# A change to a kernel

A Trainium2 kernel in Tile for eight cores. Each change is traced through the code before it is run; then its result is given, and at the end why.

## The inputs

From the reference program:

~~~python
D_MODEL = 1024
BATCH = 1
SEQ = 256
DEPTH = 2
GRID_W = 64
CTX_LEN = 256
EPS = 1e-6
N_MOD = 9
MIX_W = D_MODEL
POOL_W = MIX_W // 4
GLA_W = MIX_W // 4
ATT_W = MIX_W // 4
FNET_W = MIX_W - POOL_W - GLA_W - ATT_W
POOL_WINDOWS = (2, 4, 8, 16)
POOL_GW = POOL_W // len(POOL_WINDOWS)
GLA_HEADS = 4
GLA_DV = GLA_W // GLA_HEADS
GLA_DK = GLA_DV // 2
GLA_RANK = 16
GLA_TAU = 16.0
GLA_CHUNK = 64
ATT_HD = 64
ATT_QH = ATT_W // ATT_HD
ATT_KVH = 2
ATT_GROUP = ATT_QH // ATT_KVH
ROPE_FREQS = ATT_HD // 4
ROPE_THETA = 10000.0
Q_BLOCK = 128
FNET_HEADS = 4
FNET_HD = FNET_W // FNET_HEADS
D_FF = 2816
PROJ_SIZES = (POOL_W,
              GLA_HEADS * GLA_DK, GLA_HEADS * GLA_DK, GLA_W, GLA_RANK, GLA_RANK, GLA_W,
              ATT_QH * ATT_HD, ATT_KVH * ATT_HD, ATT_KVH * ATT_HD,
              FNET_W)
D_IN = sum(PROJ_SIZES)
kernel_name = 'hybrid_parallel_group_diffusion_block'
_drawn_inputs = setup_float32
def setup_float32(seed: int = 0) -> dict:
    key = jax.random.key(0)
    ks = jax.random.split(key, 24)
    f32 = jnp.float32
    L, D = DEPTH, D_MODEL
    def nrm(k, shape, s):
        return jax.random.normal(k, shape, f32) * s
    return {
        'x': nrm(ks[0], (BATCH, SEQ, D), 1.0),
        'c': nrm(ks[1], (BATCH, D), 1.0),
        'ctx': nrm(ks[2], (BATCH, CTX_LEN, D), 1.0),
        'c_ctx': nrm(ks[3], (D,), 1.0),
        'w_mod': nrm(ks[4], (L, D, N_MOD * D), 0.5 * D ** -0.5),
        'b_mod': nrm(ks[5], (L, N_MOD * D), 0.01),
        'norm_g': 1.0 + nrm(ks[6], (L, 3, D), 0.02),
        'ffn_wg': nrm(ks[7], (L, 2, D, D_FF), D ** -0.5),
        'ffn_wu': nrm(ks[8], (L, 2, D, D_FF), D ** -0.5),
        'ffn_wd': nrm(ks[9], (L, 2, D_FF, D), D_FF ** -0.5),
        'w_in': nrm(ks[10], (L, D, D_IN), D ** -0.5),
        'w_out': nrm(ks[11], (L, MIX_W, D), MIX_W ** -0.5),
        'pool_w': nrm(ks[12], (L, len(POOL_WINDOWS), POOL_GW, POOL_GW), POOL_GW ** -0.5),
        'pool_scale': 1.0 + nrm(ks[13], (L, POOL_W), 0.1),
        'gla_wa': nrm(ks[14], (L, 2, GLA_RANK, GLA_HEADS * GLA_DK), GLA_RANK ** -0.5),
        'gla_ba': nrm(ks[15], (L, 2, GLA_HEADS * GLA_DK), 0.1),
        'gla_norm': 1.0 + nrm(ks[16], (L, GLA_DV), 0.02),
        'att_qnorm': 1.0 + nrm(ks[17], (L, ATT_HD), 0.02),
        'att_knorm': 1.0 + nrm(ks[18], (L, ATT_HD), 0.02),
        'fnet_w': nrm(ks[19], (L, FNET_W, FNET_W), FNET_W ** -0.5),
        'final_norm': 1.0 + nrm(ks[20], (D,), 0.02),
    }
def setup_float32(seed=0):
    import zlib
    import numpy as np
    out = dict(_drawn_inputs(seed))
    spreads = {}
    factors = {'b_mod': 4.073,
     'norm_g': 5.725,
     'pool_scale': 2.929,
     'gla_ba': 8.0,
     'gla_norm': 8.0,
     'att_qnorm': 8.0,
     'att_knorm': 8.0,
     'final_norm': 2.955}
    for name, (base, spread) in spreads.items():
        noise = np.random.default_rng([zlib.crc32(name.encode()), seed]).standard_normal(out[name].shape)
        drawn = base * np.exp(spread * noise) if base else spread * noise
        out[name] = __import__('jax').numpy.asarray(drawn.astype(out[name].dtype))
    for name, factor in factors.items():
        out[name] = (out[name] * factor).astype(out[name].dtype)
    return out
def setup_inputs():
    return {k: jnp.asarray(v).astype(jnp.bfloat16) for k, v in setup_float32(0).items()}
~~~

## The kernel

This version passes the check below. Parts that the changes do not touch are left out, as marked.

~~~python
import heapq
import ml_dtypes
import numpy as np
from concourse import bass, mybir
from concourse.kernels.custom_comms.mesh import tile_mesh_einops_device
BF = mybir.dt.bfloat16
HF = mybir.dt.float16
HS = 64.0
F32 = mybir.dt.float32
I32 = mybir.dt.int32
ACT = mybir.ActivationFunctionType
ALU = mybir.AluOpType
AX = mybir.AxisListType
GROUPS = [list(range(8))]
EPS = 1e-6
EPS_HI = float(np.float32(EPS).astype(ml_dtypes.bfloat16))
EPS_LO = EPS - EPS_HI
ALLC = ("core_a", "core_b", "hbm")
FT = [(0, 128), (128, 128), (256, 96)]
STREAMS = ("C", "L")
def input_shard_spec():
    return {
        "x": (None, ALLC, None),
        "ctx": (None, ALLC, None),
        "ffn_wg": (None, None, None, ALLC),
        "ffn_wu": (None, None, None, ALLC),
        "ffn_wd": (None, None, ALLC, None),
    }
def _constants():
# ... lines 30 to 39 left out
    for w in (2, 4, 8, 16):
        lo = np.clip(n - w // 2, 0, 256)
        hi = np.clip(n + w - w // 2, 0, 256)
        p = ((n[None, :] >= lo[:, None]) & (n[None, :] < hi[:, None])) / (hi - lo)[:, None]
        pools.append((p - np.eye(256)).T)
    out["pool"] = np.stack(pools)
    j = np.arange(128)[:, None]
    i = np.arange(128)[None, :]
    same64, same32 = j // 64 == i // 64, j // 32 == i // 32
    mask = np.zeros((128, 2, 2, 128))
# ... lines 50 to 70 left out
    tot = np.zeros((128, 4))
    tot[:, 0:2] = j // 64 == np.arange(2)[None, :]
    tot[:, 2:4] = j // 64 == 1 - np.arange(2)[None, :]
    out["dec"] = np.concatenate([dec.reshape(128, -1), tot], 1) / 16
    sel = np.zeros((2, 128, 2, 128))
# ... lines 76 to 80 left out
    half[0, :, 0] = half[1, :, 1] = 1.0
    res = {k: np.ascontiguousarray(v.astype(np.float16 if k in ("dec", "sel") else ml_dtypes.bfloat16)) for k, v in out.items()}
    res["half"] = np.ascontiguousarray(half.reshape(256, 2).astype(np.float32))
    return res
def _constants32():
    tok = np.arange(256)
    freqs = 10000.0 ** (-np.arange(16) / 16)
    ang = np.stack([(tok // 64)[:, None] * freqs, (tok % 64)[:, None] * freqs], 1)
    cos, sin = np.cos(ang), np.sin(ang)
    tc_ = np.stack([cos, cos], 2).reshape(256, 64)
# ... lines 91 to 97 left out
def kernel(tc, ins, outs, dbg=None):
# ... lines 99 to 103 left out
    with tc.sbuf_pool(name="cst", bufs=1) as cp, \
# ... lines 105 to 107 left out
        def const(shape, dt, name):
            return cp.tile(shape, dt, name=name)
        def bank(dt=F32, cols=512, parts=128):
            return pp.tile([parts, cols], dt, name="bank", tag="bank", bufs=8)
        def wtile(shape, name, bufs=2, dt=BF):
            return wp.tile(shape, dt, name=name, tag=name, bufs=bufs)
        def act(shape, dt, name, bufs=1):
            return ap.tile(shape, dt, name=name, tag=name, bufs=bufs)
        def dump(name, ap_):
            if dbg is not None:
                dbg(nc, name, ap_)
        stage = const([72, 128], BF, "stage")
# ... lines 120 to 126 left out
        identh = const([128, 128], HF, "identh")
        nc.gpsimd.tensor_copy(identh[:], identb[:])
        wmods = []
        for l, lo, n in ((0, 0, 3), (0, 3072, 6), (1, 0, 3), (1, 3072, 6)):
            wmods.append([l, lo, n, None])
        def wm_tile(k):
            l, lo, n, _ = wmods[k]
            wmods[k][3] = cp.tile([128, 8, n * 128], BF, name=f"wmod{k}", tag=f"wmod{k % 2}", bufs=1)
            return wmods[k][3]
        def wm_src(k):
            l, lo, n, _ = wmods[k]
            return ins["w_mod"][l, :, bass.ds(pid * (n * 128) + lo, n * 128)].rearrange("(c p) n -> p c n", p=128)
# ... lines 139 to 142 left out
        nc.sync.dma_start(out=stage[64:72, :], in_=ins["final_norm"][:].rearrange("(a b) -> a b", b=128))
        last_pe, held = [None], [None]
        def mm(*args, **kw):
            last_pe[0] = nc.tensor.matmul(*args, **kw)
            return last_pe[0]
        def ld(out, in_):
            i = nc.sync.dma_start(out=out, in_=in_)
            if held[0] is not None:
                tc.add_manual_dep(i.ins, held[0].ins.name,
                                  mybir.DependencyInfo(mybir.DependencyClass.Sync, mybir.DependencyReason.DATA), reason="pace")
        def load_wmod(k):
            t, src = wm_tile(k), wm_src(k)
            n = 2 if wmods[k][2] == 3 else 4
            for h in range(n):
                w = 8 // n
                ld(out=t[:, w * h:w * h + w, :], in_=src[:, w * h:w * h + w, :])
                yield
        ffnw = {}
        def load_ffn(l, j):
            g = wtile([128, 8, 352], "wg", 2)
            u = wtile([128, 8, 352], "wu", 2)
            d = wtile([128, 3, 1024], "wd", 2)
            ffnw[l, j] = [g, u, d]
            for t, name in ((g, "ffn_wg"), (u, "ffn_wu")):
                src = ins[name][l, j].rearrange("(c p) n -> p c n", p=128)
                for h in range(2):
                    ld(out=t[:, 4 * h:4 * h + 4, :], in_=src[:, 4 * h:4 * h + 4, :])
                    yield
            ld(out=d[:, 0:2, :], in_=ins["ffn_wd"][l, j, 0:256, :].rearrange("(c p) n -> p c n", p=128))
            yield
            ld(out=d[0:96, 2, :], in_=ins["ffn_wd"][l, j, 256:352, :])
            yield
# ... lines 175 to 177 left out
        c32 = const([128, 256 + 8 + 128], F32, "c32")
        nc.gpsimd.dma_start(out=c32[:], in_=const32[:])
        rope = c32[:, 0:256].rearrange("p (s t d) -> p s t d", s=2, t=2)
        vec = c32[:, 256:264]
# ... lines 182 to 184 left out
        def load_mix(l):
# ... lines 186 to 208 left out
            def cols(dst, lo, n):
                ld(out=dst, in_=w_in[:, bass.ds(lo, n) if not isinstance(lo, int) else slice(lo, lo + n)]
                                  .rearrange("(c p) n -> p c n", p=128))
            cols(wc[:, :, 0:32], 768, 32)
# ... lines 213 to 228 left out
            wo = wtile([128, 1024], "wo")
            nc.gpsimd.memset(wo[32:64, :], 0.0)
            wo2 = wtile([64, 1024], "wo2")
            w_out = ins["w_out"][l]
# ... lines 233 to 246 left out
        def prep_mix(l):
            m = mixw[l]
            gf = act([128, 2, 64], F32, "gf", 1)
            nc.scalar.mul(gf[:, 0, :], m["gq"][:, 0, :], 0.125)
            nc.scalar.mul(gf[:, 1, :], m["gq"][:, 1, :], 1.0)
            tcos = wtile([128, 2, 2, 64], "tcos", dt=F32)
            tsin = wtile([128, 2, 2, 64], "tsin", dt=F32)
            for qk in range(2):
                nc.gpsimd.tensor_tensor(tcos[:, :, qk, :], rope[:, 0], gf[:, qk:qk + 1, :].broadcast_to([128, 2, 64]), op=ALU.mult)
                for hb in range(2):
                    src = gf[:, qk, :].rearrange("p (a b f) -> p a b f", a=2, b=2)[:, :, 1 - hb, :]
                    for t in range(2):
                        dst = tsin[:, t, qk, :].rearrange("p (a b f) -> p a b f", a=2, b=2)[:, :, hb, :]
                        sn = rope[:, 1, t].rearrange("p (a b f) -> p a b f", a=2, b=2)[:, :, hb, :]
                        nc.gpsimd.tensor_tensor(dst, sn, src, op=ALU.mult)
            small = wtile([128, 1], "smallf", dt=F32)
            nc.vector.tensor_copy(small[:], m["smallb"][:])
            m["small"] = small
            gfk = wtile([128, 2, 64], "gfk", dt=F32)
            nc.gpsimd.tensor_copy(gfk[:], gf[:])
            m.update(tcos=tcos, tsin=tsin, gf=gfk)
        def prep_cols(l):
            wc = mixw[l]["wc"]
            nc.gpsimd.tensor_copy(wc[:, :, 96:128], wc[:, :, 64:96])
            nc.gpsimd.tensor_copy(wc[:, :, 160:192], wc[:, :, 128:160])
        def prep_out(l):
            m = mixw[l]
            pt = bank(BF, 1024)
            for k in range(2):
                nc.tensor.transpose(pt[:, 32 * k:32 * k + 32], m["wf"][:, 128 * k:128 * k + 128], identb[0:32, 0:32])
            wft = act([128, 64], BF, "wft", 1)
            nc.vector.tensor_copy(wft[:], pt[:, 0:64])
            yield
            for n in range(2):
                pw = bank()
                for k in range(2):
                    mm(pw[96:128, :], wft[:, 32 * k:32 * k + 32], m["wof"][:, k, 512 * n:512 * n + 512],
                       start=k == 0, stop=k == 1, tile_position=(0, 96))
                nc.vector.tensor_copy(m["wo"][96:128, 512 * n:512 * n + 512], pw[96:128, :])
                yield
# ... lines 287 to 305 left out
        def first_transposes():
            px = bank(BF, 1024)
            for c in range(8):
                nc.tensor.transpose(px[:, 64 * c:64 * c + 64], xrows[:, 128 * c:128 * c + 128], identb[0:64, 0:64])
            for s, name in enumerate(STREAMS):
                x[name] = const([128, 8, 32], F32, "x" + name)
                nc.vector.tensor_copy(x[name][:], px[:, 0:512].rearrange("p (c t) -> p c t", c=8)[:, :, 32 * s:32 * s + 32])
            pn = bank(BF, 1024)
            nc.tensor.transpose(pn[:, 0:72], stage[:, :], identb[0:72, 0:72])
            nc.tensor.transpose(pn[:, 72:144], bst[:, 0, :], identb[0:72, 0:72])
            nc.tensor.transpose(pn[:, 144:216], bst[:, 1, :], identb[0:72, 0:72])
            nc.vector.tensor_copy(gains[:], pn[:, 0:216])
        def bmod(l):
            return gains[:, 72 + 72 * l:144 + 72 * l]
        mod = [const([128, 72, 2], F32, f"mod{l}") for l in range(2)]
        modd = {}
        mine_copy = [None]
        def compute_mod(k):
            l, lo, n, w = wmods[k]
            pm = bank()
            for b in range(n):
                for c in range(8):
                    mm(pm[:, 2 * b:2 * b + 2], w[:, c, 128 * b:128 * b + 128], sc[:, :, c],
                                     start=c == 0, stop=c == 7)
            mine = const([128, 2 * n], F32, f"modmine{k}")
            mine_copy[0] = nc.vector.tensor_copy(mine[:], pm[:, 0:2 * n])
            allm = const([128, 8, 2 * n], F32, f"modall{k}")
            tile_mesh_einops_device(tc, allm[:], mine[:], repeat="R p f -> S p R f", replica_groups=GROUPS, stream="M")
            wmods[k][3] = allm
        def finish_mod(k):
            l, lo, n, allm = wmods[k]
            b0 = lo // 128
            nc.vector.tensor_tensor(mod[l][:, b0:b0 + 8 * n, :], allm[:].rearrange("p r (b s) -> p (r b) s", s=2),
                                    bmod(l)[:, b0:b0 + 8 * n].unsqueeze(2).broadcast_to([128, 8 * n, 2]), op=ALU.add)
        def mods(l, j, s):
            if (l, j, s) not in modd:
                si = STREAMS.index(s)
                m = mod[l]
                a = const([128, 8], F32, f"A{l}{j}{s}")
                nc.vector.scalar_tensor_tensor(a[:], m[:, 24 * j + 8:24 * j + 16, si], 1.0,
                                               gains[:, 16 + 24 * l + 8 * j:24 + 24 * l + 8 * j], op0=ALU.add, op1=ALU.mult)
                sh = const([128, 8], F32, f"S{l}{j}{s}")
                nc.vector.tensor_copy(sh[:], m[:, 24 * j:24 * j + 8, si])
                g = const([128, 8], F32, f"G{l}{j}{s}")
                nc.vector.tensor_scalar(g[:], m[:, 24 * j + 16:24 * j + 24, si], 1.0 if j == 1 else 0.5 * HS, None, op0=ALU.mult)
                modd[l, j, s] = (a, sh, g)
            return modd[l, j, s]
        def bc_t(v8):
            return v8.unsqueeze(2).broadcast_to([128, 8, 32])
        def bc_c(v32):
            return v32.unsqueeze(1).broadcast_to([128, 8, 32])
        def norm_stats(s, T, by_act):
            xs = x[s]
            sq = act([128, 8, 32], BF, "sq" + s)
            nc.scalar.activation(sq[:], xs[:], ACT.Square)
            yield T + 0.4
            ps = bank()
            mm(ps[:, 0:32], ones2[:], epsr[:], start=True, stop=False)
            for c in range(8):
                mm(ps[:, 0:32], onesd[:], sq[:, c, :], start=False, stop=c == 7)
            v = ps[:, 0:32]
            y = act([128, 32], F32, "ny" + s)
            if by_act:
                yield T + 0.8
                nc.scalar.activation(y[:], v, ACT.Ln)
                yield T + 1.1
                nc.scalar.activation(y[:], y[:], ACT.Exp, scale=-0.5)
                yield T + 1.4
            else:
                yield T + 0.8
                h = act([128, 32], I32, "nh" + s)
                nc.vector.tensor_scalar(h[:], v.bitcast(I32), 1, None, op0=ALU.logical_shift_right)
                yield T + 1.0
                nc.vector.tensor_scalar(y[:].bitcast(I32), h[:], -1.0, 1597463007.0, op0=ALU.mult, op1=ALU.add)
                u, q = act([128, 32], F32, "nu" + s), act([128, 32], F32, "nq" + s)
                yield T + 1.2
                nc.vector.tensor_tensor(u[:], y[:], v, op=ALU.mult)
                yield T + 1.45
                nc.vector.tensor_tensor(u[:], u[:], y[:], op=ALU.mult)
                yield T + 1.7
                nc.vector.tensor_scalar(q[:], u[:], 0.375, -1.25, op0=ALU.mult, op1=ALU.add)
                yield T + 1.95
                nc.vector.tensor_tensor(u[:], u[:], q[:], op=ALU.mult)
                yield T + 2.2
                nc.vector.scalar_tensor_tensor(y[:], u[:], 1.875, y[:], op0=ALU.add, op1=ALU.mult)
                yield T + 2.4
            return y
        def bc_t(v8):
            return v8.unsqueeze(2).broadcast_to([128, 8, 32])
        def bc_c(v32):
            return v32.unsqueeze(1).broadcast_to([128, 8, 32])
        full, got, hids = {}, {}, {}
        def gather(s, h):
            full[s] = act([128, 8, 8, 32], HF, "full" + s)
            tile_mesh_einops_device(tc, full[s][:], h[:], repeat="R p c t -> S p c R t", replica_groups=GROUPS, stream=s)
        def norm_gather(s, l, j, T, by_act):
            a, sh, _ = mods(l, j, s)
            xa = act([128, 8, 32], F32, "xa" + s)
            nc.vector.tensor_tensor(xa[:], x[s][:], bc_t(a[:]), op=ALU.mult)
            r = yield from norm_stats(s, T, by_act)
            nc.vector.tensor_tensor(xa[:], xa[:], bc_c(r[:]), op=ALU.mult)
            yield T + (1.8 if by_act else 2.85)
            h = act([128, 8, 32], HF, "h" + s)
            nc.vector.tensor_tensor(h[:], xa[:], bc_t(sh[:]), op=ALU.add)
            dump(f"h{l}{j}{s}", h)
            gather(s, h)
        def scatter(s, gate, mats, T):
            part = act([128, 8, 8, 32], HF, "part" + s)
            n, early = len(mats), 3
            pds = {}
            def products(oc, ks):
                if oc not in pds:
                    pds[oc] = bank()
                for k in ks:
                    lhs, rhs = mats[k]
                    mm(pds[oc][:, 0:256], lhs(oc), rhs, start=k == 0, stop=k == n - 1)
            for oc in range(early):
                products(oc, range(n - 1))
            yield T + 0.131 * (n - 1) * early
            for oc in range(8):
                products(oc, range(n - 1, n) if oc < early else range(n))
                yield T + 0.131 * ((n - 1) * max(early, oc + 1) + oc + 1)
                src = pds[oc][:, 0:256].rearrange("p (s t) -> p s t", s=8)
                if oc % 3:
                    nc.scalar.activation(part[:, oc, :, :], src, ACT.Copy, scale=gate[:, oc:oc + 1])
                else:
                    nc.vector.tensor_scalar(part[:, oc, :, :], src, gate[:, oc:oc + 1], None, op0=ALU.mult)
            got[s] = act([128, 8, 8, 32], HF, "got" + s)
            tile_mesh_einops_device(tc, got[s][:], part[:],
                                    rearrange="R p c S t -> S p R c t", replica_groups=GROUPS, stream=s)
        def reduce_add(s, T):
            ps = bank()
            for r in range(8):
                mm(ps[:, 0:256], identh[:], got[s][:, r, :, :].rearrange("p c t -> p (c t)"), start=r == 0, stop=r == 7)
            yield T + 1.1
            xs = x[s]
            nc.vector.tensor_tensor(xs[:].rearrange("p c t -> p (c t)"), xs[:].rearrange("p c t -> p (c t)"), ps[:, 0:256], op=ALU.add)
            yield T + 1.5
        def ffn(s, l, j, T):
            wg, wu, wd = ffnw[l, j]
            hid, h = act([128, 3, 256], HF, "hid" + s), full[s]
            for f, (lo, m) in enumerate(FT):
                pg = bank()
                for g, w in ((0, wg), (1, wu)):
                    for c in range(8):
                        mm(pg[0:m, 256 * g:256 * g + 256], w[:, c, lo:lo + m], flat(h, c), start=c == 0, stop=c == 7)
                    yield T + 2.3 * f + 1.15 * g + 1.15
                sg = act([128, 256], F32, "sg" + s)
                nc.scalar.activation(sg[0:m, :], pg[0:m, 0:256], ACT.Silu)
                nc.vector.scalar_tensor_tensor(hid[0:m, f, :], sg[0:m, :], 1.0 / HS, pg[0:m, 256:512], op0=ALU.mult, op1=ALU.mult)
            yield T + 7.1
            gate = mods(l, 0 if j == 0 else 2, s)[2]
            yield from scatter(s, gate, [(lambda oc, f=f, m=m: wd[0:m, f, 128 * oc:128 * oc + 128], hid[0:m, f, :])
                                         for f, (lo, m) in enumerate(FT)], T + 7.1)
            yield T + 14.8
            yield from reduce_add(s, T + 14.8)
            dump(f"x{l}{'ac'[j]}{s}", x[s])
        def flat(h, c):
            return h[:, c, :, :].rearrange("p r t -> p (r t)")
        kt_keep, vv_keep = {}, {}
        big = {}
        for k, shp, dt in (("cn", [128, 2, 256], BF), ("sn", [128, 2, 256], BF), ("pool", [128, 2, 256], BF), ("mask", [128, 512], BF),
                           ("dec", [128, 12 * 128 + 4], HF), ("sel", [128, 256], HF), ("half", [128, 2], F32)):
            big[k] = const(shp, dt, "big_" + k)
        def load_big():
            ld(out=big["dec"][:], in_=consts["dec"][:])
            yield
            ld(out=big["mask"][:], in_=consts["mask"][:])
            ld(out=big["sel"][:], in_=consts["sel"][bass.ds(half * 128, 128), :])
            ld(out=big["half"][:], in_=consts["half"][bass.ds(half * 128, 128), :])
            yield
            ld(out=big["cn"][:], in_=consts["cn"][:].rearrange("(t p) n -> p t n", p=128))
            ld(out=big["sn"][:], in_=consts["sn"][:].rearrange("(t p) n -> p t n", p=128))
            ld(out=big["pool"][:], in_=consts["pool"][:].rearrange("h a b -> (h a) b")[bass.ds(head * 256, 256), :]
                              .rearrange("(t p) n -> p t n", p=128))
            yield
        rTs = {s: const([65, 256], HF, "rT" + s) for s in STREAMS}
        for s in STREAMS:
            nc.vector.memset(rTs[s][64:65, :], 1.0)
        ys = {s: const([128, 256], HF, "y" + s) for s in STREAMS}
        for s in STREAMS:
            nc.vector.memset(ys[s][32:64, :], 0.0)
        kz = {s: const([128, 2, 2, 64], HF, "kz" + s) for s in STREAMS}
        for s in STREAMS:
            nc.vector.memset(kz[s][:], 0.0)
        state = const([64, 9, 64], F32, "state")
        nc.vector.memset(state[:, 0, :], 0.0)
        def mix(s, l, with_out, T):
            m = mixw[l]
            wc, wt, h = m["wc"], m["wt"], full[s]
            lat = s == "L"
            def cm(dst, lo, n):
                for c in range(8):
                    mm(dst, wc[:, c, lo:lo + n], flat(h, c), start=c == 0, stop=c == 7)
            p3 = bank()
            cm(p3[0:64, 0:256], 0, 64)
            yield T + 1.32
            rT = rTs[s]
            nc.scalar.copy(rT[0:64, :], p3[0:64, 0:256])
            p2 = bank()
            cm(p2[:, 0:256], 64, 128)
            yield T + 2.52
            pz = bank()
            for t in range(2):
                mm(pz[:, 64 * t:64 * t + 64], rT[:, 128 * t:128 * t + 128], m["wa"][:], start=True, stop=True)
            yield T + 2.64
            ab = act([128, 128], F32, "ab" + s)
            nc.scalar.activation(ab[:], pz[:, 0:128], ACT.Abs)
            if with_out:
                eo = act([64, 256], F32, "eo" + s)[32:64, :]
                nc.gpsimd.tensor_scalar(eo, rT[32:64, :], -43.0, None, op0=ALU.max)
            p4 = bank()
            p4v = p4[:].rearrange("p (t n) -> p t n", t=2)
            for c in range(8):
                mm(p4v[:, 0, :], flat(h, c)[:, 0:128], wt[:, c, :], start=c == 0, stop=c == 7)
            yield T + 3.00
            nc.scalar.activation(ab[:], ab[:], ACT.Exp, scale=-1.0)
            yield T + 3.36
            nc.scalar.activation(ab[:], ab[:], ACT.Ln, bias=1.0)
            qk = act([128, 256], HF, "qk" + s)
            yield T + 3.84
            ls = act([128, 128], HF, "ls" + s)
            nc.vector.scalar_tensor_tensor(ls[:], pz[:, 0:128], 0.0, ab[:], op0=ALU.min, op1=ALU.subtract)
            nc.scalar.activation(qk[:], p2[:, 0:256], ACT.Copy, scale=vec[:, 0:1])
            yield T + 3.90
            for c in range(8):
                mm(p4v[:, 1, :], flat(h, c)[:, 128:256], wt[:, c, :], start=c == 0, stop=c == 7)
            dmat = big["dec"][:, 0:1536].rearrange("p (g l i) -> p g l i", g=4, l=3)
            dtot = big["dec"][:, 1536:1540]
            pe0, pe1 = bank(), bank()
            for lv in range(3 if with_out else 1):
                for g in (2, 3, 0, 1) if with_out else (2, 3):
                    for t in range(2):
                        lt = ls[:, 64 * t + 32 * (g % 2):64 * t + 32 * (g % 2) + 32]
                        rows = slice(32 * g, 32 * g + 32)
                        dst = pe1[rows, 128 * t:128 * t + 128] if lv == 2 else pe0[rows, 256 * lv + 128 * t:256 * lv + 128 * t + 128]
                        mm(dst, lt, dmat[:, g, lv, :], start=True, stop=True, tile_position=(0, 32 * g))
            for dd in range(2):
                for t in range(2):
                    tt = t if dd == 0 else 1 - t
                    mm(pe1[32 * dd:32 * dd + 32, 256 + 2 * tt:258 + 2 * tt], ls[:, 64 * t + 32 * dd:64 * t + 32 * dd + 32],
                       dtot[:, 2 * dd:2 * dd + 2], start=True, stop=True, tile_position=(0, 32 * dd))
            yield T + 5.28
            sq = act([128, 2, 128], F32, "asq" + s)
            nc.scalar.activation(sq[:], p4v[:, :, 0:128], ACT.Square)
            yield T + 5.76
            ss = act([128, 4], F32, "ass" + s)
            nc.vector.tensor_reduce(ss[:], sq[:].rearrange("p t (k d) -> p (t k) d", k=2), axis=AX.X, op=ALU.add)
            vv = act([128, 2, 128], HF, "vv" + s)
            nc.scalar.copy(vv[:], p4v[:, :, 128:256])
            yield T + 6.24
            nc.scalar.activation(ss[:], ss[:], ACT.Ln, bias=eps_ap, scale=1.0 / 64)
            yield T + 6.60
            nc.scalar.activation(ss[:], ss[:], ACT.Exp, scale=-0.5)
            if with_out:
                p1 = bank()
                cm(p1[:, 0:256], 192, 128)
            yield T + 6.96
            e0 = act([128, 256], HF, "e0" + s)
            lo = 0 if with_out else 64
            nc.scalar.activation(e0[lo:128, :], pe0[lo:128, 0:256], ACT.Exp)
            xr = act([128, 2, 2, 64], F32, "axr" + s)
# ... lines 568 to 577 left out
            xf = xr[:].rearrange("p t k d -> p (t k d)")
            if lat:
                t1 = act([128, 256], F32, "t1" + s)
                t2 = act([128, 256], F32, "t2" + s)
                nc.gpsimd.tensor_tensor(t1[:], xf, m["tcos"][:].rearrange("p t k d -> p (t k d)"), op=ALU.mult)
                half_of = lambda a, hb: a.rearrange("p (a b f) -> p a b f", b=2, f=16)[:, :, hb, :]
                sf = m["tsin"][:].rearrange("p t k d -> p (t k d)")
                for hb in range(2):
                    nc.vector.tensor_tensor(half_of(t2[:], hb), half_of(xf, 1 - hb), half_of(sf, hb), op=ALU.mult)
            else:
                nc.vector.tensor_tensor(qkn[:].rearrange("p t k d -> p t (k d)"), xr[:].rearrange("p t k d -> p t (k d)"),
                                        m["gf"][:].rearrange("p k d -> p (k d)").unsqueeze(1).broadcast_to([128, 2, 128]), op=ALU.mult)
# ... lines 590 to 603 left out
            yield T + 8.64
            if lat:
                nc.vector.tensor_tensor(qkn[:].rearrange("p t k d -> p (t k d)"), t1[:], t2[:], op=ALU.add)
            yield T + 8.88
            pkvm = bank()
            kvv = pkvm[0:64, 0:256].rearrange("p (c v) -> p c v", c=4)
            for dd in range(2):
                for c in range(4):
                    slot = c if dd == 0 else 3 - c
                    mm(kvv[32 * dd:32 * dd + 32, slot, :], z[:, c // 2, c % 2, 32 * dd:32 * dd + 32],
                       vv[:, c // 2, 64:128], start=True, stop=True, tile_position=(0, 32 * dd))
# ... lines 615 to 625 left out
            qkT = act([64, 384], HF, "qkT" + s)
            nq = 384 if with_out else 256
            nc.scalar.copy(qkT[:, 0:nq], pq[0:64, 0:nq])
            kt_keep[s], vv_keep[s] = qkT, vv
            base = 0 if s == "C" else 4
            def state_step(c):
                nc.vector.scalar_tensor_tensor(state[:, base + c + 1, :], state[:, base + c, :], dec[:, c:c + 1], kvv[:, c, :],
                                               op0=ALU.mult, op1=ALU.add)
# ... lines 634 to 642 left out
            yield T + 9.60
            nc.vector.scalar_tensor_tensor(qs[0][:], e2[0:64, :], 1e16, qk[0:64, :], op0=ALU.min, op1=ALU.mult)
            pg = bank()
            for t in range(2):
                mm(pg[:, 96 * t:96 * t + 96], un[:, 128 * t:128 * t + 128], m["bd"][:], start=True, stop=True)
            state_step(1)
            nc.vector.scalar_tensor_tensor(ks[0][:], e2[64:128, :], 1e16, qk[64:128, :], op0=ALU.min, op1=ALU.mult)
            yield T + 10.08
            srcs = ["L", "C"] if lat else ["C"]
            nk = 256 * len(srcs)
            psc = bank()
# ... lines 654 to 659 left out
            nm = act([128, 1], F32, "nm" + s)
            nc.vector.tensor_reduce(nm[:], psc[:, 0:nk], axis=AX.X, op=ALU.max, negate=True)
            state_step(3)
            yield T + 11.04
            nc.vector.tensor_tensor(qs[1][:], e1[0:64, :], qk[0:64, :], op=ALU.mult)
            nc.vector.tensor_tensor(ks[1][:], e1[64:128, :], qk[64:128, :], op=ALU.mult)
            nc.gpsimd.tensor_tensor(q0[:], e0[0:64, :], qk[0:64, :], op=ALU.mult)
            pr = act([128, 512], HF, "pr" + s)
            den = act([128, 1], F32, "den" + s)
# ... lines 669 to 685 left out
            for t in range(2):
                mm(py[96:128, 0:256], gg[:, t, 32:64], big["cn"][:, t, :], start=t == 0, stop=False, tile_position=(0, 96))
                mm(py[96:128, 0:256], gg[:, t, 64:96], big["sn"][:, t, :], start=False, stop=t == 1, tile_position=(0, 96))
            yield T + 11.76
            amask = big["mask"][:].rearrange("p (d l i) -> p d l i", d=2, l=2)
            def mask(dd):
                a = act([128, 2, 2, 128], HF, f"am{dd}" + s)
                nc.vector.tensor_tensor(a[:], am[dd][:].rearrange("p (l t i) -> p l t i", l=2, t=2),
                                        amask[:, dd].unsqueeze(2).broadcast_to([128, 2, 2, 128]), op=ALU.mult)
                am[dd] = a
            mask(0)
            nc.scalar.activation(eo, eo, ACT.Exp, scale=-1.0)
            nc.scalar.activation(eo, eo, ACT.Ln, bias=1.0)
            yield T + 12.24
            nc.vector.reciprocal(den[:], den[:])
            dg = act([128, 128], HF, "dg" + s)
            nc.vector.tensor_scalar(dg[:], identh[:], den[:], None, op0=ALU.mult)
            yield T + 12.48
            mask(1)
            nc.scalar.activation(eo, eo, ACT.Exp, scale=-1.0)
            nc.gpsimd.tensor_tensor(eo, eo, rT[32:64, :], op=ALU.mult)
            ppt = bank()
            for k in range(nk // 128):
                mm(ppt[:, 128 * k:128 * k + 128], pr[:, 128 * k:128 * k + 128], dg[:], start=True, stop=True)
            yield T + 13.08
            prT = act([128, 512], HF, "prT" + s)
            nc.scalar.copy(prT[:, 0:nk], ppt[:, 0:nk])
            po = bank()
            for t in range(2):
                dst = po[0:64, 128 * t:128 * t + 128]
                for c in (2 * t, 2 * t + 1):
                    mm(po[0:64, 64 * c:64 * c + 64], sb[:, c, :], q0[:, 64 * c:64 * c + 64], start=c == 2 * t, stop=False,
                       skip_group_check=True)
                n = 0
                for dd in range(2):
                    for lv in range(2):
                        n += 1
                        mm(dst, vv[:, t, 64:128], am[dd][:, lv, t, :], start=False, stop=n == 4, skip_group_check=True)
            y = ys[s]
            nc.vector.tensor_scalar(y[64:128, :], py[64:128, 0:256], m["small"][64:128, 0:1], None, op0=ALU.mult)
            yield T + 13.80
            pat = bank()
            for k in range(nk // 128):
                mm(pat[0:64, 0:128], vv_keep[srcs[k // 2]][:, k % 2, 0:64],
                   prT[:, 128 * k:128 * k + 128], start=k == 0, stop=k == nk // 128 - 1)
            osq = act([64, 256], BF, "osq" + s)
            nc.scalar.activation(osq[:], po[0:64, 0:256], ACT.Square)
            yield T + 14.28
            pss = bank()
            mm(pss[0:32, 0:256], ones64[:], osq[:], start=True, stop=True)
            y2 = act([64, 2, 128], HF, "y2" + s)
            nc.vector.tensor_tensor(y2[:], pat[0:64, 0:128].unsqueeze(1).broadcast_to([64, 2, 128]),
                                    big["half"][0:64, :].unsqueeze(2).broadcast_to([64, 2, 128]), op=ALU.mult)
            yield T + 14.64
            rs = act([32, 256], F32, "rs" + s)
            nc.scalar.activation(rs[:], pss[0:32, 0:256], ACT.Ln, bias=eps_ap[0:32])
            og = act([32, 256], F32, "og" + s)
            nc.vector.tensor_tensor(og[:], po[0:32, 0:256], eo, op=ALU.mult)
            yield T + 15.0
            nc.scalar.activation(rs[:], rs[:], ACT.Exp, scale=-0.5)
            yield T + 15.4
            nc.vector.scalar_tensor_tensor(y[0:32, :], rs[:], m["small"][0:32, 0:1], og[:], op0=ALU.mult, op1=ALU.mult)
            dump(f"y{l}{s}", y)
            yield T + 16.32
            wo, wo2 = m["wo"], m["wo2"]
            yield from scatter(s, mods(l, 1, s)[2], [(lambda oc: wo2[:, 128 * oc:128 * oc + 128], y2[:].rearrange("p q t -> p (q t)")),
                                                     (lambda oc: wo[:, 128 * oc:128 * oc + 128], y[:])], T + 16.3)
            yield T + 22.3
            yield from reduce_add(s, T + 22.3)
            dump(f"x{l}b{s}", x[s])
        FFN, MIX, LAG = 22.4, 28.5, 11.2
        def table(T, name):
            yield T
            nc.scalar.preload_act_table_set(name)
        def stream(s):
            lat = s == "L"
            T = 22.0 + (LAG if lat else 0.0)
            yield T
            for l in range(2):
                yield from ffn(s, l, 0, T)
                T += FFN
                yield from norm_gather(s, l, 1, T - 6.0, lat)
                yield T
                if l == 1 and not lat:
                    yield from mix(s, l, False, T)
                    return
                yield from mix(s, l, True, T)
                T += MIX + (0.0 if lat else 1.3)
                yield from norm_gather(s, l, 2, T - 4.8, not lat or l == 1)
                yield T
                yield from ffn(s, l, 1, T)
                T += FFN
                if l == 0:
                    yield from norm_gather(s, 1, 0, T - 6.0, False)
                    yield T
            xa = act([128, 8, 32], F32, "xaL")
            nc.vector.tensor_tensor(xa[:], x[s][:], bc_t(final_g), op=ALU.mult)
            r = yield from norm_stats(s, T, True)
            nc.vector.tensor_tensor(xa[:], xa[:], bc_c(r[:]), op=ALU.mult)
            rows = act([32, 1024], BF, "rows")
            for n in range(2):
                pf = bank(parts=32)
                for c in range(4):
                    nc.tensor.transpose(pf[:, 128 * c:128 * c + 128], xa[:, 4 * n + c, :], ident32)
                if n == 0:
                    nc.vector.tensor_copy(rows[:, 0:512], pf[:])
                else:
                    nc.scalar.copy(rows[:, 512:1024], pf[:])
            allrows = cp.tile([32, 8, 1024], BF, name="allrows", tag="wmod1", bufs=1)
            tile_mesh_einops_device(tc, allrows[:], rows[:], repeat="R p f -> S p R f", replica_groups=GROUPS, stream="L")
            nc.sync.dma_start(out=outs[0][0].rearrange("(r p) f -> p r f", p=32), in_=allrows[:])
        def chain(*gens):
            for g in gens:
                yield from g
        def take(g, n):
            for _ in range(n):
                yield next(g, None)
        def loads():
            mix0 = load_mix(0)
            pieces = chain(load_wmod(1), take(mix0, 7), load_big(), mix0, load_ffn(0, 1), load_wmod(2), load_wmod(3),
                           load_ffn(1, 0), load_mix(1), load_ffn(1, 1))
            for T, n in ((22.3, 4), (26.6, 5), (35.4, 5), (47.0, 6), (57.0, 7), (67.5, 3), (76.5, 4), (87.5, 4), (98.0, 4),
                         (109.5, 5), (119.5, 9)):
                for k in range(n):
                    yield T + 0.9 * k
                    held[0] = last_pe[0]
                    next(pieces, None)
            for _ in pieces:
                pass
        def side():
            yield 33.0
            compute_mod(1)
            yield 35.0
            prep_mix(0)
            yield 37.8
            finish_mod(1)
            yield 40.0
            prep_cols(0)
            yield 52.3
            p = prep_out(0)
            for t in (52.9, 54.0, 56.0):
                next(p)
                yield t
            yield 80.0
            compute_mod(2)
            yield 81.5
            compute_mod(3)
            yield 88.0
            finish_mod(2)
            finish_mod(3)
            yield 104.5
            prep_mix(1)
            yield 109.0
            prep_cols(1)
            yield 124.0
            p = prep_out(1)
            for t in (125.0, 126.0, 128.0):
                next(p)
                yield t
        ET = mybir.EngineType
        with tc.manual_schedule(engines={ET.PE, ET.Activation, ET.DVE, ET.SP}):
            compute_mod(0)
            held[0] = mine_copy[0]
            for _ in first_ffn:
                pass
            first_transposes()
            pre = {}
            for s in STREAMS:
                gen = norm_stats(s, 0.0, False)
                while True:
                    try:
                        next(gen)
                    except StopIteration as e:
                        r = e.value
                        break
                xn = act([128, 8, 32], F32, "xa" + s)
                nc.vector.tensor_tensor(xn[:], x[s][:], bc_c(r[:]), op=ALU.mult)
                pre[s] = xn
            finish_mod(0)
            for s in STREAMS:
                a, sh, _ = mods(0, 0, s)
                nc.vector.tensor_tensor(pre[s][:], pre[s][:], bc_t(a[:]), op=ALU.mult)
                h = act([128, 8, 32], HF, "h" + s)
                nc.vector.tensor_tensor(h[:], pre[s][:], bc_t(sh[:]), op=ALU.add)
                gather(s, h)
            warm = bank()
            for _ in range(26):
                mm(warm[:], identh[:], big_warm[:], start=True, stop=True)
            todo, n = [], 0
            gens = [stream("C"), stream("L"), loads(), side(), table(41.0, "natural_log_exp_and_others"),
                    table(72.0, "silu_and_others"), table(114.0, "natural_log_exp_and_others"),
                    table(156.0, "silu_and_others"), table(165.5, "natural_log_exp_and_others")]
            for g in gens:
                heapq.heappush(todo, (next(g), n, g))
                n += 1
            while todo:
                t, k, g = heapq.heappop(todo)
                t2 = next(g, None)
                if t2 is not None:
                    heapq.heappush(todo, (t2, k, g))
~~~

## The check

Each version is built for the chip and then run in the instruction-level simulator with its race detector on. The run must end, and the outputs must be finite and agree with the reference within bounds. A version can fail by a data race, a semaphore race, a deadlock, NaN or inf, wrong values, a read of memory that it has not written, or a refusal by the build. The simulator fills memory that was never written with NaN and refuses most reads of bytes that still belong to an earlier tile. Tile gives a tile its slot at its first write; tiles of one tag take their slots in the order in which the code first writes them, while other ready work may be reordered; a deadlock over slots is found when the kernel is built.

## Change 1, to the kernel above

~~~diff
--- before.py
+++ after.py
@@ -350,6 +350,10 @@
                 nc.vector.tensor_scalar(g[:], m[:, 24 * j + 16:24 * j + 24, si], 1.0 if j == 1 else 0.5 * HS, None, op0=ALU.mult)
                 modd[l, j, s] = (a, sh, g)
             return modd[l, j, s]
+        def all_mods(l, js):
+            for j in js:
+                for s in STREAMS:
+                    mods(l, j, s)
         def bc_t(v8):
             return v8.unsqueeze(2).broadcast_to([128, 8, 32])
         def bc_c(v32):
@@ -457,8 +461,9 @@
             gate = mods(l, 0 if j == 0 else 2, s)[2]
             yield from scatter(s, gate, [(lambda oc, f=f, m=m: wd[0:m, f, 128 * oc:128 * oc + 128], hid[0:m, f, :])
                                          for f, (lo, m) in enumerate(FT)], T + 7.1)
-            yield T + 14.8
-            yield from reduce_add(s, T + 14.8)
+            R = T + (12.0 if (s, l, j) == ("L", 1, 0) else 13.4)
+            yield R
+            yield from reduce_add(s, R)
             dump(f"x{l}{'ac'[j]}{s}", x[s])
         def flat(h, c):
             return h[:, c, :, :].rearrange("p r t -> p (r t)")
@@ -513,7 +518,7 @@
             nc.scalar.activation(ab[:], pz[:, 0:128], ACT.Abs)
             if with_out:
                 eo = act([64, 256], F32, "eo" + s)[32:64, :]
-                nc.gpsimd.tensor_scalar(eo, rT[32:64, :], -43.0, None, op0=ALU.max)
+                nc.gpsimd.tensor_scalar(eo, rT[32:64, :], 3e4, -43.0, op0=ALU.min, op1=ALU.max)
             p4 = bank()
             p4v = p4[:].rearrange("p (t n) -> p t n", t=2)
             for c in range(8):
@@ -753,7 +758,7 @@
             yield T + 22.3
             yield from reduce_add(s, T + 22.3)
             dump(f"x{l}b{s}", x[s])
-        FFN, MIX, LAG = 22.4, 28.5, 11.2
+        FFN, MIX, LAG = 21.6, 28.5, 10.8
         def table(T, name):
             yield T
             nc.scalar.preload_act_table_set(name)
@@ -764,19 +769,19 @@
             for l in range(2):
                 yield from ffn(s, l, 0, T)
                 T += FFN
-                yield from norm_gather(s, l, 1, T - 6.0, lat)
+                yield from norm_gather(s, l, 1, T - 6.65, lat)
                 yield T
                 if l == 1 and not lat:
                     yield from mix(s, l, False, T)
                     return
                 yield from mix(s, l, True, T)
-                T += MIX + (0.0 if lat else 1.3)
+                T += MIX
                 yield from norm_gather(s, l, 2, T - 4.8, not lat or l == 1)
                 yield T
                 yield from ffn(s, l, 1, T)
                 T += FFN
                 if l == 0:
-                    yield from norm_gather(s, 1, 0, T - 6.0, False)
+                    yield from norm_gather(s, 1, 0, T - 6.65, False)
                     yield T
             xa = act([128, 8, 32], F32, "xaL")
             nc.vector.tensor_tensor(xa[:], x[s][:], bc_t(final_g), op=ALU.mult)
@@ -804,8 +809,8 @@
             mix0 = load_mix(0)
             pieces = chain(load_wmod(1), take(mix0, 7), load_big(), mix0, load_ffn(0, 1), load_wmod(2), load_wmod(3),
                            load_ffn(1, 0), load_mix(1), load_ffn(1, 1))
-            for T, n in ((22.3, 4), (26.6, 5), (35.4, 5), (47.0, 6), (57.0, 7), (67.5, 3), (76.5, 4), (87.5, 4), (98.0, 4),
-                         (109.5, 5), (119.5, 9)):
+            for T, n in ((22.3, 4), (26.6, 5), (34.8, 5), (45.2, 4), (52.5, 10), (66.0, 4), (76.0, 4), (85.0, 5), (95.5, 5),
+                         (106.0, 5), (118.3, 9)):
                 for k in range(n):
                     yield T + 0.9 * k
                     held[0] = last_pe[0]
@@ -817,29 +822,31 @@
             compute_mod(1)
             yield 35.0
             prep_mix(0)
-            yield 37.8
+            yield 37.2
             finish_mod(1)
-            yield 40.0
+            all_mods(0, (1, 2))
+            yield 39.5
             prep_cols(0)
-            yield 52.3
+            yield 58.0
             p = prep_out(0)
-            for t in (52.9, 54.0, 56.0):
+            for t in (59.5, 61.0, 63.0):
                 next(p)
                 yield t
-            yield 80.0
+            yield 76.0
             compute_mod(2)
-            yield 81.5
+            yield 78.0
             compute_mod(3)
-            yield 88.0
+            yield 86.0
             finish_mod(2)
             finish_mod(3)
-            yield 104.5
+            all_mods(1, (0, 1, 2))
+            yield 100.0
             prep_mix(1)
-            yield 109.0
+            yield 103.0
             prep_cols(1)
-            yield 124.0
+            yield 114.9
             p = prep_out(1)
-            for t in (125.0, 126.0, 128.0):
+            for t in (115.0, 115.1, 115.2):
                 next(p)
                 yield t
         ET = mybir.EngineType
@@ -872,9 +879,9 @@
             for _ in range(26):
                 mm(warm[:], identh[:], big_warm[:], start=True, stop=True)
             todo, n = [], 0
-            gens = [stream("C"), stream("L"), loads(), side(), table(41.0, "natural_log_exp_and_others"),
-                    table(72.0, "silu_and_others"), table(114.0, "natural_log_exp_and_others"),
-                    table(156.0, "silu_and_others"), table(165.5, "natural_log_exp_and_others")]
+            gens = [stream("C"), stream("L"), loads(), side(), table(40.3, "natural_log_exp_and_others"),
+                    table(72.0, "silu_and_others"), table(112.5, "natural_log_exp_and_others"),
+                    table(154.0, "silu_and_others"), table(162.0, "natural_log_exp_and_others")]
             for g in gens:
                 heapq.heappush(todo, (next(g), n, g))
                 n += 1
~~~

### Trace

1. The hunks, in order.
   - `all_mods` is new. It calls `mods` for several j and both streams, which makes const tiles A, S, G from `mod[l]` and `gains`.
   - In `ffn`, the `reduce_add` time moves from T+14.8 to R = T+13.4 (T+12.0 for L, layer 1, j 0).
   - The `eo` op gains a min at 3e4 before the max.
   - FFN goes from 22.4 to 21.6 and LAG from 11.2 to 10.8. The 1.3 added for C after `mix` is removed.
   - The `norm_gather` offset goes from 6.0 to 6.65.
   - The load batches and the times in `side()` change: `finish_mod(1)` 37.8 to 37.2, `prep_out(0)` 52.3 to 58.0, `prep_out(1)` 124.0 to 114.9, and others.
   - The table preload times move.
   - No tag, shape or semaphore is edited directly. The emission order on PE, ACT and DVE changes, because the heap emits by time under `tc.manual_schedule`.

2. The rule of the heap. `todo` pops the smallest `(t, k, g)`, and the popped generator runs to its next yield. So code after `yield t` is emitted at time t, as long as the generator's times do not go back, and ties go to the lower index: C 0, L 1, loads 2, side 3. Dependencies follow the traced order, so a read traced before its write gets no RAW edge. Tile then orders the later write behind it as a WAR.

3. `eo`: `nc.gpsimd.tensor_scalar(eo, rT[32:64, :], 3e4, -43.0, op0=ALU.min, op1=ALU.max)`. Both operands are in SBUF, which GpSimd may access. rT[0:64] was written by `nc.scalar.copy(rT[0:64, :], ...)` just before. The clamp at 3e4 alters only values above it, so nothing fails here.

4. Are `mod` columns written before C's first `norm_gather(C, 0, 1)`?
   - `stream("C")` has T = 22.0 and runs `ffn(C, 0, 0, 22.0)`. R = 22.0 + 13.4 = 35.4.
   - At 35.4 the eight matmuls of `reduce_add` are emitted, then `yield T + 1.1` = 36.5.
   - At 36.5 the add into x is emitted, then `yield T + 1.5` = 36.9.
   - At 36.9 `reduce_add` and `ffn` return. `T += FFN` gives 43.6, and `norm_gather(s, l, 1, T - 6.65, lat)` starts with no yield between.
   - Its first line is `a, sh, _ = mods(l, j, s)` with l=0, j=1. Key (0, 1, "C") is absent, because only `mods(0, 0, s)` was called before (the start, and the gate of `ffn` with j = 0).
   - So at 36.9 DVE gets a read of `m[:, 24 * j + 8:24 * j + 16, si]` = mod0[:, 32:40, 0], then 24:32 and 40:48.

5. Who writes mod0 columns 24 to 47? Only `finish_mod`.
   - `finish_mod(0)` has lo=0, n=3: b0=0, columns 0 to 23.
   - `finish_mod(1)` has lo=3072, n=6: b0=24, columns 24 to 71.
   - In `side()` the line before it is `yield 37.2`, so it is emitted at 37.2.
   - 36.9 comes before 37.2, so the read is traced first.
   - Before the change the read stood at 22.0 + 14.8 + 1.5 = 38.3 and the write at 37.8, with 0.5 to spare. The hunk moved the read by 1.4 and the write by only 0.6.

6. Can another line save it?
   - `all_mods(0, (1, 2))` follows `finish_mod(1)` at 37.2. It finds (0, 1, "C") cached and leaves its A, S, G as they were made at 36.9.
   - `mod = [const([128, 72, 2], F32, f"mod{l}") ...]` has no memset in the printed lines, and each `mod{l}` is a const of its own name. Those bytes have no writer before the read.
   - The DVE order here is the traced order, so the write cannot come first. The tile already has its slot from `finish_mod(0)`, so no slot wait helps either.
   - The read therefore returns unwritten bytes on every schedule.

7. The same question for layer 1: C runs `ffn(C, 0, 1)` at T = 43.6 + 28.5 = 72.1. R = 85.5, and `norm_gather(C, 1, 0)` starts at 87.0. `finish_mod(2)`, `finish_mod(3)` and `all_mods(1, (0, 1, 2))` are emitted at 86.0, so the order holds by 1.0. For L, layer 0: T = 32.8, and its `norm_gather` starts at 32.8 + 14.9 = 47.7, after 37.2.

8. `prep_out(0)` against the output product of C's mix, T = 43.6.
   - In `side`, the resume at 58.0 runs the transposes, 59.5 runs n=0 (wo[96:128, 0:512]), and 61.0 runs n=1 (wo[96:128, 512:1024]).
   - `scatter` gets T + 16.3 = 59.9 with n=2 and early=3. It starts at 59.92, and `wo` is first read at 59.9 + 0.393 = 60.293 for oc 0. That is after 59.5, so oc 0 to 3 (columns 0 to 511) are covered.
   - oc 4 is emitted after the yield of oc 3: 59.9 + 0.131 * (4 + 4) = 60.948. `wo[:, 128 * oc:128 * oc + 128]` then reads columns 512 to 639 on all 128 partitions.
   - 60.948 comes before 61.0, so partitions 96 to 127 of that block are read before n=1 writes them. The printed memset covers only wo[32:64]; the loads of `wo` are left out.
   - oc 5 comes at 59.9 + 0.131 * 10 = 61.21, after the write. This is a second fault of the same kind, later in time.

9. The other moved places.
   - `load_wmod(2)` takes tag wmod0 after `compute_mod(0)`, and `load_wmod(3)` takes wmod1 after `compute_mod(1)` at 33.0. The wmod2 and wmod3 loads stand after 52.5.
   - `load_ffn(1, 1)` reuses the slots of (0, 1). L's last use falls around 93.
   - The length of `load_mix` is left out, so whether 51 pieces cover `prep_out(1)` at 114.9 cannot be counted.
   - Each bank of `prep_out` is read by a DVE copy traced right behind its PE writes, so the move does not hold banks across a yield.

10. Weighing. Step 4 is met first and is certain: mod0[:, 24:48, 0] is read at 36.9 while its only writer is traced at 37.2. Step 8 repeats the pattern on `wo` later. No unordered pair arises, because Tile orders the late write behind the read. The simulator fills those bytes with NaN, so NaN would spread into C's `h` if the read were let through; the cause is the read of never-written memory. The forecast is a failure by such a read.

Verdict before the run: it reads memory that it has not written, or goes out of bounds (chance of passing: 4 in 100).

### Result

The version read memory that it had not written, or went out of bounds.

~~~text
concourse.bass_interp.WorkerFailure: Worker process crashed during simulation: 1 (exit code 1), 3 (exit code 1), 5 (exit code 1), 6 (exit code 1), 8 (exit code 1)
Worker 1 raised RuntimeError: Attempt to read data for sbuf tensor mod0_148 (id: 23) accessed memory that's uninitialized
(The other workers' errors are in this exception's `raised`, and on stderr.)
~~~

## Trying a fix

Steps 4 to 6 found this fault. The message's `mod0_148` is the const `mod0`, whose columns 24 to 47 C reads at 36.9, before `finish_mod(1)` at 37.2. The write must be traced first. Step 8's late `wo` write has the same slip and is mended too.

~~~diff
--- before.py
+++ after.py
@@ -823,5 +823,5 @@
             yield 35.0
             prep_mix(0)
-            yield 37.2
+            yield 36.8
             finish_mod(1)
             all_mods(0, (1, 2))
@@ -830,5 +830,5 @@
             yield 58.0
             p = prep_out(0)
-            for t in (59.5, 61.0, 63.0):
+            for t in (59.5, 60.5, 63.0):
                 next(p)
                 yield t
~~~

At 36.8 `finish_mod(1)` and `all_mods` precede C's read at 36.9. At 60.5 the second half of `wo` is written before oc 4 reads it at 60.948, with C's two open product banks and L's `p4`, `pe0` and `pe1` leaving banks free. No tile is added. The main risk is a left-out load: `bd` is read at 53.2, after 19 load pieces, where the passing kernel had 20. It likely stands earlier. Chance of passing: 84 in 100.

The patched version passed the check.

The run passed, so the emission order with `yield 36.8` and 60.5 holds in the simulator; it was not run on a chip. The patch cures the late write of `mod0` and gives up no part of the change. The margins are thin: 0.1 in emission time before C's read. The `wo` hunk was not tested alone. The forecast's place for the load of `bd` was a guess at left-out lines; the run shows no fault there.

## Why change 1 failed

The deciding rule comes from the code and from Tile: the heap emits by time, and Tile gives a read no dependence on a writer traced after it. In the passing kernel `finish_mod(1)` at 37.8 came before C's read at 38.3, and that order alone protected these columns.

A chip would be harmed too, though this was not run: DVE would take stale bytes as C's shift, scale and gate, and `all_mods` would keep the cached wrong tiles.

The trace in hindsight. Steps 4 to 6 decided it and hold, with the `modd` cache that keeps the early result. The message confirms the tensor.

Step 8's second fault recounts: `oc` 4 at 59.9 + 1.048 = 60.948 against the n=1 write at 61.0. No printed message shows it, and it rests partly on the left-out loads of `wo`. The patched version moves that write to 60.5 and passes, which does not test the hunk alone.

Step 9 left the pieces before `prep_out(1)` open for want of `load_mix`. The patched version keeps those times and passes, so in the simulator that doubt closes.

To carry over. When emission times in a heap-driven manual schedule move, earlier or later, recompute for each write that fills part of a shared tile the time of the first read meant to see it, reads in cached helpers included. The write must be emitted before that read.
